# A change to a kernel

A Trainium2 kernel in Tile. Each change is traced through the code before it is run; then its result is given, and at the end why.

## The inputs

From the reference program:

~~~python
D_MODEL = 2048
BATCH = 1
SEQ = 256
DEPTH = 1
N_HEADS = 16
QK_NOPE_DIM = 128
ROPE_DIM = 64
V_HEAD_DIM = 128
Q_LORA_RANK = 512
KV_LORA_RANK = 512
MLA_WIDTH = N_HEADS * V_HEAD_DIM
CONV_WIDTH = D_MODEL
CONV_K = 3
ROPE_THETA = 10000.0
RMS_EPS = 1e-6
BLOCK_Q = 128
IN_SPLIT = [
    Q_LORA_RANK,
    KV_LORA_RANK,
    ROPE_DIM,
    MLA_WIDTH,
    CONV_WIDTH,
    CONV_WIDTH,
    CONV_WIDTH,
    CONV_WIDTH,
    D_MODEL,
    D_MODEL,
]
IN_TOTAL = sum(IN_SPLIT)
kernel_name = "hybrid_mla_shortconv_gated_merge"
_drawn_inputs = setup_inputs
def setup_inputs(seed: int = 0) -> dict:
    key = jax.random.key(seed)
    ks = jax.random.split(key, 16)
    f32 = jnp.float32
    def w(k, shape, fan_in):
        return jax.random.normal(k, shape, f32) * (fan_in ** -0.5)
    def gain(k, n):
        return 1.0 + 0.02 * jax.random.normal(k, (n,), f32)
    x = jax.random.normal(ks[0], (BATCH, SEQ, D_MODEL), f32)
    start = jax.random.randint(ks[1], (BATCH, 1), 0, 1024, dtype=jnp.int32)
    positions = start + jnp.arange(SEQ, dtype=jnp.int32)[None, :]
    return {
        "x": x,
        "positions": positions,
        "pre_norm_g": gain(ks[2], D_MODEL),
        "w_in": w(ks[3], (D_MODEL, IN_TOTAL), D_MODEL),
        "q_a_norm_g": gain(ks[4], Q_LORA_RANK),
        "w_q_b": w(ks[5], (Q_LORA_RANK, N_HEADS * (QK_NOPE_DIM + ROPE_DIM)), Q_LORA_RANK),
        "kv_a_norm_g": gain(ks[6], KV_LORA_RANK),
        "w_kv_b": w(ks[7], (KV_LORA_RANK, N_HEADS * (QK_NOPE_DIM + V_HEAD_DIM)), KV_LORA_RANK),
        "conv_w": w(ks[8], (CONV_K, CONV_WIDTH), CONV_K),
        "w_o_mla": w(ks[9], (MLA_WIDTH, D_MODEL), MLA_WIDTH),
        "w_o_conv": w(ks[10], (CONV_WIDTH, D_MODEL), CONV_WIDTH),
        "w_out": w(ks[11], (D_MODEL, D_MODEL), D_MODEL),
        "post_norm_g": gain(ks[12], D_MODEL),
    }
def setup_inputs(seed=0):
    import zlib
    import numpy as np
    out = dict(_drawn_inputs(seed))
    spreads = {}
    factors = {'q_a_norm_g': 8.0, 'kv_a_norm_g': 8.0, 'post_norm_g': 4.103}
    for name, (base, spread) in spreads.items():
        noise = np.random.default_rng([zlib.crc32(name.encode()), seed]).standard_normal(out[name].shape)
        drawn = base * np.exp(spread * noise) if base else spread * noise
        out[name] = __import__('jax').numpy.asarray(drawn.astype(out[name].dtype))
    for name, factor in factors.items():
        out[name] = (out[name] * factor).astype(out[name].dtype)
    return out
~~~

## The kernel

This version passes the check below. Parts that the changes do not touch are left out, as marked.

~~~python
import math
from contextlib import ExitStack
import numpy as np
import concourse.bass as bass
import concourse.tile as tile
from concourse import mybir
from concourse._compat import with_exitstack
from concourse.masks import make_causal_mask, make_identity
F32 = mybir.dt.float32
F32R = mybir.dt.float32r
I32 = mybir.dt.int32
AF = mybir.ActivationFunctionType
ALU = mybir.AluOpType
PSUM = bass.MemoryType.PSUM
P = 128
S = 256
NT = S // P
D = 2048
KD = D // P
H = 16
DN = 128
DR = 64
DV = 128
R = 512
KR = R // P
HG = 2
NG = H // HG
HV = 4
NV = H // HV
EPS = 1e-6
SCALE = 1.0 / math.sqrt(DN + DR)
MASKED = -3e38
UNIT = 2048
LINE = 32
HALF = UNIT // 2
SQ = S // 4
XW = S + R
PV = {}
_at = 0
for _name, _n in (
    ("pre_g", KD), ("q_g", KR), ("kv_g", KR),
    ("freq", 1), ("sign", 1),
):
    PV[_name] = (_at, _n)
    _at += _n
PV_N = _at
def _two_pi():
    from fractions import Fraction
    return Fraction("6.28318530717958647692528676655900576839433879875021164195")
def _parts_exact(bits, n):
    from fractions import Fraction
    x = _two_pi()
    out = []
    for _ in range(n):
        e = math.frexp(float(x))[1]
        q = Fraction(2) ** (e - bits)
        c = (x / q).__floor__() * q
        out.append(float(c))
        x -= c
    return out
FINE = _parts_exact(9, 7)
COARSE = _parts_exact(16, 3)
_terms = [(2.0**29 * c, 0, c) for c in FINE] + [(2.0**14 * c, 1, c) for c in FINE]
TERMS = [(w, c) for m, w, c in sorted(_terms, reverse=True) if m > 2.0**-29]
@with_exitstack
def tile_layer(ctx: ExitStack, tc: tile.TileContext, xw, x, pos, pvec, post_g, wc, wz, wcv, wkr, wqk, wqr, wv, cwr, wsq, out):
    nc = tc.nc
    def matmul(*a, **kw):
        return tc.keep_in_program_order(nc.tensor.matmul(*a, **kw))
    def transpose(*a):
        return tc.keep_in_program_order(nc.tensor.transpose(*a))
    const = ctx.enter_context(tc.tile_pool(name="const", bufs=1))
    top = ctx.enter_context(tc.tile_pool(name="top", bufs=1, side="right"))
    ssq = top.tile([P, NT, LINE // 2], F32, name="ssq")
    part = top.tile([P, LINE], F32, name="part")[:, :NT]
    row_s = [top.tile([P, LINE], F32, name=f"fss{t}")[:, :1] for t in range(NT)]
    row_r = [top.tile([P, LINE], F32, name=f"frr{t}")[:, :1] for t in range(NT)]
    top.tile([P, 184], F32, name="top_pad")
    wpool = ctx.enter_context(tc.tile_pool(name="wpool", bufs=1))
    psum = ctx.enter_context(tc.tile_pool(name="psum", bufs=1, space=PSUM))
    dram = ctx.enter_context(tc.tile_pool(name="dram", bufs=1, space=bass.MemoryType.DRAM))
    plan = []
    def add(ap, width=UNIT):
        plan.append((ap, width))
        return len(plan) - 1
    u_qa = [add(xw[i], 2 * XW) for i in range(KD // 2)]
    u_ckv = [add(wc[k]) for k in range(4)]
    u_kr = add(wkr, HALF)
    u_gate, u_head, u_grp = [[0] * 4 for _ in range(NV)], [[0] * 4 for _ in range(H)], {}
    made = {h: [] for h in range(H)}
    for h in range(H):
        g, second = divmod(h, HG)
        if g + 1 < NG:
            made[h].append(("a" if second else "r", g + 1))
    first = [("a", 0), ("r", 0), ("v", 0)]
    order = []
    for h in range(H):
        if h % HV == 0:
            order += [("z", 4 * (h // HV) + i) for i in range(2)]
            order += [("v", h // HV)] if h else []
            order += [("z", 4 * (h // HV) + i) for i in range(2, 4)]
        order += (first if h == 0 else []) + [(h, 0), (h, 1), (h, 2)] + made[h] + [(h, 3)]
    for i, j in order:
        if i == "z":
            u_gate[j // 4][j % 4] = add(wz[j // 4, j % 4])
        elif i in ("a", "r", "v"):
            u_grp[i, j] = add({"a": wqk, "r": wqr, "v": wv}[i][j], R if i == "r" else UNIT)
        else:
            u_head[i][j] = add(wcv[i, j])
    u_d = [[[add(wsq[n, c, k]) for k in range(4)] for n in range(4)] for c in range(4)]
    out_order = [(c, k) for c in range(2) for k in range(3)] + [(0, 3), (1, 3)]
    out_order += [(c, k) for c in (2, 3) for k in range(4)]
    u_out = {ck: add(wsq[4, ck[0], ck[1]]) for ck in out_order}
    raws, splits, early = {}, {}, {}
    done = {"raw": 0, "split": 0}
    def load_raw(i):
        ap, w = plan[i]
        t = early.get(i)
        if t is None:
            t = wpool.tile([P, UNIT], F32, name=f"raw{i}", tag="raw", bufs=3)
        cuts = {0: (S, XW, 2 * XW), 1: (0, XW, 2 * XW), 2: (0, XW, 2 * XW)}.get(i, (0, w))
        for a, b in zip(cuts[:-1], cuts[1:]):
            nc.sync.dma_start(out=t[:, a:b], in_=ap[:, a:b])
        raws[i] = t
        if i == u_ckv[1]:
            tc.keep_in_program_order(nc.sync.dma_start(out=x_tok, in_=x))
    def split_unit(i):
        t, w = raws.pop(i), plan[i][1]
        parts = []
        if i == u_kr:
            t = t[:, :w].rearrange("p (k c) -> p k c", k=KD)
            for h in range(2):
                both = wpool.tile([P, HALF], F32R, name=f"whi{i}_{h}", tag="whi", bufs=5)
                both = both[:, :].rearrange("p (k j c) -> p k j c", k=KD // 2, j=2)
                ks = slice(h * KD // 2, (h + 1) * KD // 2)
                split_act(both[:, :, 0], both[:, :, 1], t[:, ks])
                parts.append(both.rearrange("p k j c -> p k (j c)"))
            splits[i] = parts
            return
        if i <= u_qa[-1]:
            hi, lo = (wpool.tile([P, HALF], F32R, name=f"{o}{i}", tag=o, bufs=5) for o in ("whi", "wlo"))
            for j in range(2):
                k, o = 2 * i + j, j * XW
                src = x_first if k == 0 else t[:, o : o + S]
                split_scaled(x_both, src, k)
                split_act(hi[:, j * R : (j + 1) * R], lo[:, j * R : (j + 1) * R], t[:, o + S : o + XW], True)
            splits[i] = [(hi, lo)]
            return
        for h in range(0, w, HALF):
            n = min(HALF, w - h)
            if u_out[3, 0] <= i < u_out[3, 3]:
                hi, lo = (op.tile([P, HALF], F32R, name=f"w{o}{i}_{h}") for o in ("hi", "lo"))
            else:
                hi = wpool.tile([P, HALF], F32R, name=f"whi{i}_{h}", tag="whi", bufs=5)
                lo = wpool.tile([P, HALF], F32R, name=f"wlo{i}_{h}", tag="wlo", bufs=5)
            split_act(hi[:, :n], lo[:, :n], t[:, h : h + n])
            parts.append((hi, lo))
        splits[i] = parts
    def ahead(i, raw=3, split=1):
        while done["raw"] < min(i + raw, len(plan)):
            load_raw(done["raw"])
            done["raw"] += 1
        while done["split"] < min(i + 1 + split, len(plan)):
            while done["raw"] <= done["split"]:
                load_raw(done["raw"])
                done["raw"] += 1
            split_unit(done["split"])
            done["split"] += 1
    def take(i):
        ahead(i)
        parts = splits.pop(i)
        def piece(j, n):
            o = j * n
            h, o = o // HALF, o % HALF
            return parts[h][0][:, o : o + n], parts[h][1][:, o : o + n]
        return piece
    def bank(name, tag="mm", bufs=4):
        return psum.tile([P, 512], F32, name=name, tag=tag, bufs=bufs)
    def product(ps, a, b, first, last):
        (ah, al), (bh, bl) = a, b
        matmul(ps, ah, bh, start=first, stop=False)
        matmul(ps, ah, bl, start=False, stop=False)
        matmul(ps, al, bh, start=False, stop=last)
    def halves(blocks):
        for ps, w, both, first, _ in blocks:
            matmul(ps[:, :], w[0], both, start=first, stop=False)
        for ps, w, both, _, last in blocks:
            matmul(ps[:, :S], w[1], both[:, :S], start=False, stop=last)
    def split_act(hi, lo, src, keep=False):
        a = nc.scalar.activation(hi, src, AF.Copy)
        b = nc.vector.tensor_tensor(lo, src, hi.bitcast(F32), op=ALU.subtract)
        if keep:
            tc.keep_in_program_order(a)
            tc.keep_in_program_order(b)
    pv = const.tile([P, -(-PV_N // LINE) * LINE + S], F32, name="pv")
    nc.scalar.dma_start(out=pv[:, :], in_=pvec)
    x_first = pv[:, -(-PV_N // LINE) * LINE :]
    def col(name, k=0):
        o, _ = PV[name]
        return pv[:, o + k : o + k + 1]
    ident = const.tile([P, P], F32, name="ident")
    make_identity(nc, ident[:, :])
    ones = const.tile([P, P], F32, name="ones")
    nc.gpsimd.memset(ones[:, :], 1.0)
    mhalf = const.tile([P, 1], F32, name="mhalf")
    nc.gpsimd.memset(mhalf[:, :], -0.5)
    hpi = const.tile([P, 1], F32, name="hpi")
    nc.gpsimd.memset(hpi[:, :], math.pi / 2)
    warm = const.tile([P, 1], F32, name="warm")
    nc.scalar.activation(warm[:, :], mhalf[:, :], AF.Sigmoid)
    idle = bank("idle", tag="st", bufs=1)
    for _ in range(9):
        matmul(idle[:, :P], ones[:, :], ones[:, :], start=True, stop=True)
    const.tile([P, LINE - 8 + 112], F32, name="const_pad")
    cos_t = const.tile([P, S], F32, name="cos_t")
    sin_t = const.tile([P, S], F32, name="sin_t")
    r_x = const.tile([P, S], F32, name="r_x")
    r_both = const.tile([P, LINE], F32, name="r_both")
    r_col, r_sq = r_both[:, :NT], r_both[:, NT : 2 * NT]
    main = ctx.enter_context(ExitStack())
    hp = main.enter_context(tc.tile_pool(name="hp", bufs=1))
    x_both = hp.tile([P, KD, 2 * S], F32R, name="x_both")
    fstack = main.enter_context(ExitStack())
    fp = fstack.enter_context(tc.tile_pool(name="fp", bufs=1, side="right"))
    at_f = fp.tile([P, H, S], F32, name="at_f")
    cv_f = fp.tile([P, KD, S], F32, name="cv_f")
    bstack = main.enter_context(ExitStack())
    bp = bstack.enter_context(tc.tile_pool(name="bp", bufs=1, side="right"))
    qa = bp.tile([P, KR, 2 * S], F32R, name="qa")
    ckv = bp.tile([P, KR, 2 * S], F32R, name="ckv")
    kr = bp.tile([P, 2, S], F32R, name="kr")
    mask = bp.tile([P, 3 * P], F32, name="mask")
    nc.gpsimd.memset(mask[:, :], 0.0)
    for o in (0, 2 * P):
        make_causal_mask(nc, mask[:, o : o + P], mask_val=MASKED)
    lat_f = {n: at_f[:, 4 * i : 4 * i + 4, :].rearrange("p (t k) s -> p t (k s)", t=NT) for i, n in enumerate(("qa", "ckv"))}
    kr_f, kr_g = at_f[:, 8, :], at_f[:, 9, :]
    x_tok = cv_f[:, :, :].rearrange("p (t k) s -> p t (k s)", t=NT)
    n = 2 * XW // S
    for i, area in enumerate((cv_f[:, :n, :], cv_f[:, n : 2 * n, :], at_f[:, H - n :, :])):
        early[u_qa[3 + i]] = area.rearrange("p k s -> p (k s)")
    def temp(name, shape=(P, S), dt=F32, bufs=2, tag=None):
        tag, n = tag or name.rstrip("0123456789_"), shape[-1]
        if n % LINE == 0:
            return bp.tile(list(shape), dt, name=name, tag=tag, bufs=bufs)
        return bp.tile([P, -(-n // LINE) * LINE], dt, name=name, tag=tag, bufs=bufs)[:, :n]
    def turned(src, via, n):
        via = via[:, : P * n]
        v = via.rearrange("p (q k x) -> p q k x", q=4, k=n)
        nc.vector.transpose(v.rearrange("p q k x -> p k q x"), src)
        far = dram.tile([P, P * n], F32, name="far", tag=f"far{n}", bufs=4)
        def go():
            f = far[:, :].rearrange("(q y) (i m) -> i y q m", q=4, i=4)
            for i in range(4):
                m = via[32 * i : 32 * i + 32, :].rearrange("y (q m) -> y q m", q=4)
                tc.keep_in_program_order(nc.gpsimd.dma_start(out=f[i], in_=m))
        def come(dst):
            tc.keep_in_program_order(nc.gpsimd.dma_start(out=dst, in_=far[:, :]))
        return go, come
    def by_rows(t, n):
        return t.rearrange("p (i k x) -> p k i x", i=4, k=n)
    def quarters(t):
        return t.rearrange("p k (i x) -> p k i x", i=4)
    def split_scaled(dst, src, k):
        if k == 0:
            a = nc.vector.tensor_scalar(dst[:, k, :S], src, col("pre_g", k), None, op0=ALU.mult)
        else:
            a = nc.scalar.activation(dst[:, k, :S], src, AF.Copy, scale=col("pre_g", k))
        tc.keep_in_program_order(a)
        tc.keep_in_program_order(
            nc.vector.scalar_tensor_tensor(
                dst[:, k, S:], src, col("pre_g", k), dst[:, k, :S].bitcast(F32), op0=ALU.mult, op1=ALU.subtract
            )
        )
    def squares(name, chunks):
        ss = temp(f"ss_{name}", (P, NT), tag="rms_s")
        for t, (src, junk) in enumerate(chunks):
            a = nc.scalar.activation(junk, src, AF.Square, accum_out=ss[:, t : t + 1])
            if name == "x":
                tc.keep_in_program_order(a)
        return ss
    def inverse_root(r, v):
        tc.keep_in_program_order(
            nc.gpsimd.tensor_tensor(r, v, mhalf[:, :].to_broadcast([P, NT]), op=ALU.pow)
        )
# ... lines 286 to 297 left out
    def input_rows(dgs):
        rb = bank("rb", tag="st", bufs=1)
        for t in range(NT):
            matmul(rb[:, t * P : (t + 1) * P], ones[:, :], dgs[t][:, :], start=True, stop=True)
        nc.scalar.activation(r_x[:, :], rb[:, :S], AF.Copy)
    def whole(dst, ps):
        t = temp("half")
        nc.scalar.activation(t[:, :], ps[:, S:], AF.Copy)
        nc.vector.tensor_tensor(dst, ps[:, :S], t[:, :], op=ALU.add)
    def rows(dst):
        nc.vector.tensor_tensor(dst, dst, r_x[:, :], op=ALU.mult)
    def tables():
# ... lines 310 to 314 left out
        y, n1, n2, r = (temp(f"ta_{n}", (P, SQ), bufs=1) for n in "ymnr")
        def scale(*a, **kw):
            tc.keep_in_program_order(nc.gpsimd.tensor_scalar(*a, **kw))
        def minus(*a):
            tc.keep_in_program_order(nc.gpsimd.tensor_tensor(*a, op=ALU.subtract))
        tc.keep_in_program_order(nc.gpsimd.tensor_copy(y[:, :], pi[:, :]))
        scale(r[:, :], y[:, :], col("freq"), None, op0=ALU.mult)
        def less(r, n, c):
            scale(y[:, :], n[:, :], c, None, op0=ALU.mult)
            minus(r[:, :], r[:, :], y[:, :])
# ... lines 325 to 353 left out
    def rope(src, dst):
        a, b = temp("rp_a", bufs=1), temp("rp_b", bufs=1)
        nc.vector.tensor_tensor(a[:, :], src, cos_t[:, :], op=ALU.mult)
        for q in range(4):
            i, o = slice(32 * q, 32 * q + 32), slice(32 * (q ^ 1), 32 * (q ^ 1) + 32)
            nc.vector.tensor_tensor(b[o, :], src[i, :], sin_t[i, :], op=ALU.mult)
        nc.vector.tensor_tensor(dst, a[:, :], b[:, :], op=ALU.add)
    def latent_products(pss, k, w, wk):
        cols = [x_both[:, k, o : o + P] for o in (0, P, S, S + P)]
        wh, wl_ = w(wk, R)
        for i, ws, first, last in ((0, wh, True, False), (2, wh, False, False), (0, wl_, False, True)):
            for t in range(NT):
                matmul(
                    pss[t][:, :], cols[i + t], ws, start=first and k == 0, stop=last and k == KD - 1
                )
    def latent_norm(name, pss):
        f = lat_f[name]
        ss = squares(name, [(pss[t][:, :], f[:, t, :]) for t in range(NT)])
        v, r = temp(f"v_{name}", (P, NT), tag="rms_v"), temp(f"r_{name}", (P, NT), tag="rms_r")
        nc.vector.scalar_tensor_tensor(v[:, :], ss[:, :], 1.0 / R, r_sq[:, :], op0=ALU.mult, op1=ALU.mult)
        nc.vector.tensor_scalar(v[:, :], v[:, :], EPS, None, op0=ALU.add)
        inverse_root(r[:, :], v[:, :])
        nc.vector.tensor_tensor(r[:, :], r[:, :], r_col[:, :], op=ALU.mult)
        for t in range(NT):
            nc.scalar.activation(f[:, t, :], pss[t][:, :], AF.Copy, scale=r[:, t : t + 1])
    def latent_turn(name, both, g, tags):
        f = lat_f[name]
        for j2 in range(2):
# ... lines 382 to 413 left out
    ps = bank("kr")
# ... lines 415 to 422 left out
    def key_rope():
        rows(kr_f)
        rope(kr_f, kr_f)
        split_act(kr[:, 0, :], kr[:, 1, :], kr_f)
    def pair(name, shape, bufs=1):
        return [temp(f"{name}_{n}", shape, F32R, bufs, tag=f"{name}_{n}") for n in ("hi", "lo")]
    groups = {}
    def narrow(names, w, j, src):
        pss = [bank(n) for n in names]
        halves([
            (ps, w((j + i) * KR + k, P), src[:, k, :], k == 0, k == KR - 1)
            for i, ps in enumerate(pss) for k in range(KR)
        ])
        for ps in pss:
            f = temp("f")
            whole(f[:, :], ps)
            yield f
    def group_a(g):
        qn, kn = pair("qn", (P, HG, S)), temp("kn", (P, 2, HG, S), F32R, 1)
        w = take(u_grp["a", g])
        for n, src, hi, lo in (("qn", qa, qn[0], qn[1]), ("kn", ckv, kn[:, 0], kn[:, 1])):
            for j, f in enumerate(narrow([f"{n}{g}_{j}" for j in range(HG)], w, HG * (n == "kn"), src)):
                split_act(hi[:, j, :], lo[:, j, :], f[:, :])
        groups["a", g] = qn, kn
    def group_r(g):
        qr = temp("qr", (P, HG, S), F32R)
        (f,) = narrow([f"qr{g}"], take(u_grp["r", g]), 0, qa)
        rope(f[:, :], f[:, :])
        for j in range(HG):
            own, other = (slice(DR * i, DR * i + DR) for i in (j, 1 - j))
            split_act(qr[own, j, :], qr[other, j, :], f[own, :])
        groups["r", g] = qr
    def group_v(v):
        vv = pair("vv", (P, NT, HV * DV))
        w = take(u_grp["v", v])
        for t in range(NT):
            ps = bank(f"vv{v}_{t}")
            for k in range(KR):
                c = [ckv[:, k, o + t * P : o + (t + 1) * P] for o in (0, S)]
                product(ps[:, :], c, w(k, HV * DV), k == 0, k == KR - 1)
            split_act(vv[0][:, t, :], vv[1][:, t, :], ps[:, :])
        groups["v", v] = vv
    def make(i, j):
        {"a": group_a, "r": group_r, "v": group_v}[i](j)
# ... lines 467 to 471 left out
        mm = matmul
# ... lines 473 to 483 left out
        half = temp("sc_half", (P, P), bufs=1)
# ... lines 485 to 504 left out
        go, come = turned(p[:, :], temp("via", (P, 3 * P), bufs=1), 3)
        go()
        return p, lambda: come(p[:, :])
    def turn(p):
        pt = temp("pt", (P, 2, 3 * P), F32R, 1)
        hi, lo = (pt[:, j : j + 1, :].rearrange("p o (k q) -> p (o k) q", k=3) for j in range(2))
        split_act(quarters(hi), quarters(lo), by_rows(p[:, :], 3), True)
        return pt
# ... lines 513 to 517 left out
        both = o[:, :].rearrange("p (i q) -> p i q", i=2)
        mm = matmul
# ... lines 520 to 523 left out
        at = at_t[:, h // HV, :, :].rearrange("p t (i k x) -> p t i k x", i=4, k=HV)[:, :, :, j, :]
# ... lines 525 to 528 left out
    z_ps = {}
    def quarter(pss, w, i, between=None):
        for t in range(NT):
            if t and between:
                between()
            for k4 in range(4):
                k = 4 * i + k4
                a = [x_both[:, k, o + t * P : o + (t + 1) * P] for o in (0, S)]
                product(pss[t][:, :], a, w(k4, 512), k == 0, k == KD - 1)
    def gates(v, i, between=None):
        if i == 0:
            z_ps["now"] = [bank(f"z{v}_{t}") for t in range(NT)]
        quarter(z_ps["now"], take(u_gate[v][i]), i, between)
    def gates_done(v):
        for t in range(NT):
            ps, g, r = z_ps["now"][t], at_t[:, v, t, :], r_col[:, t : t + 1]
            nc.scalar.activation(g, ps[:, :], AF.Sigmoid, scale=r)
            nc.vector.scalar_tensor_tensor(g, ps[:, :], r, g, op0=ALU.mult, op1=ALU.mult)
    def gates_turn(v, t):
        g = at_t[:, v, t, :]
        go, come = turned(g, temp("cw", (P, 512), bufs=2), 4)
        go()
        return lambda: come(g)
    cv_t = cv_f[:, :, :].rearrange("p (j t k) s -> p j t (k s)", j=4, t=NT)
    cv_ps = {}
    def channels(h, i):
        if i == 0:
            cv_ps["now"] = [bank(f"cv{h}_{t}", tag="cv", bufs=2) for t in range(NT)]
        quarter(cv_ps["now"], take(u_head[h][i]), i)
        if i == 3:
            channels_done(*divmod(h, 4))
# ... lines 560 to 570 left out
    def channels_join(j, t):
        u, w = cv_t[:, j, t, :], cv_w[:, t, :]
        nc.vector.tensor_tensor(u, u, w, op=ALU.mult)
        via = temp("cw", (P, 512), bufs=2) if t else temp("mv2", (P, 512), bufs=1, tag="mv2x")
        go, come = turned(u, via, 4)
        go()
        return lambda: come(u)
    def taps(j, t):
        u, parts = cv_t[:, j, t, :], []
        def bring(dst, src):
            tc.keep_in_program_order(nc.gpsimd.dma_start(out=dst, in_=src))
# ... lines 582 to 589 left out
        def tap(d):
            cw = temp("cw", (P, 512), bufs=2)
            bring(cw[:, :], cwr[2 - d : 3 - d, 512 * j : 512 * (j + 1)].to_broadcast([P, 512]))
            return cw
        def join(dst, a, b, op):
            tc.keep_in_program_order(nc.vector.tensor_tensor(dst, a, b, op=op))
# ... lines 596 to 605 left out
    cv_w = bp.tile([P, NT, 512], F32, name="cv_w")
    tap, coming, ps_by_head = None, [], {}
    def arrive():
        coming.pop(0)()
    def score(h):
        ps_by_head[h], come = scores(h)
        coming.append(come)
    for h in range(H):
        v, at = divmod(h, HV)
# ... lines 615 to 617 left out
                    def turn_keys():
                        latent_turn("ckv", ckv, "kv_g", (("mm", 4), ("mm", 4)))
                        next(table_parts)
# ... lines 621 to 645 left out
        if at == 0:
            coming.append(gates_turn(v, 0))
        else:
            pt = turn(ps_by_head.pop(h - 1))
        channels(h, 1)
        if at == 0:
            arrive()
            coming.append(gates_turn(v, 1))
        else:
            values(h - 1, pt)
        if h == H - 2:
            score(h + 1)
        if at == 2 or h == H - 1:
            next(tap)
        if at and h < H - 1:
            arrive()
        channels(h, 2)
        if at == 0:
            arrive()
            if v:
                coming.append(channels_join(v - 1, 0))
        if at == 2 or h == H - 1:
            next(tap)
        for i in made[h]:
            make(*i)
        if h == H - 1:
            pt = turn(ps_by_head.pop(h))
        channels(h, 3)
        if at == 0:
# ... lines 675 to 680 left out
        if at == 3:
            coming.append(channels_join(v, 1))
        if at == 1:
            tap = taps(v, 1)
            next(tap)
        elif at == 3 and h + 1 < H or h == H - 2:
            tap = taps(v, 0)
            next(tap)
    coming.append(channels_join(3, 0))
    while coming:
        arrive()
    bstack.close()
    cp = main.enter_context(tc.tile_pool(name="cp", bufs=1))
    at_both = cp.tile([P, H, 2 * S], F32R, name="at_both")
    cv_both = cp.tile([P, KD, 2 * S], F32R, name="cv_both")
    dp = main.enter_context(tc.tile_pool(name="dp", bufs=1))
    def split_turned(src, both, c, t):
        ks, ts = slice(4 * c, 4 * c + 4), slice(t * P, (t + 1) * P)
        lo = slice(t * P + S, (t + 1) * P + S)
        split_act(quarters(both[:, ks, ts]), quarters(both[:, ks, lo]), by_rows(src, 4), True)
    def split_branch(i):
        for t in range(NT):
            split_turned(at_t[:, i, t, :], at_both, i, t)
    def split_channels(i):
        j, t = divmod(i, NT)
        split_turned(cv_t[:, j, t, :], cv_both, j, t)
    def tokens(c, n, cols):
        pss = [bank(f"sq{c}_{n}_{t}") for t in range(NT)]
        for kk in range(4):
            w = take(u_d[c][n][kk])
            if c == 0 and n == 0:
                split_branch(kk)
            if c == 0 and n in (1, 2):
                split_channels(4 * (n - 1) + kk)
            for t in range(NT):
                for k4 in range(4):
                    k = 4 * kk + k4
                    a = [cols[:, k, o + t * P : o + (t + 1) * P] for o in (0, S)]
                    product(pss[t][:, :], a, w(k4, 512), k == 0, k == KD - 1)
        return pss
    def wide(name, t, bufs=1):
        return dp.tile([P, 512], F32, name=f"{name}{t}", tag=f"{name}{t}", bufs=bufs)
    def features(c, m, m_both):
        for t in range(NT):
            split_turned(m[t][:, :], m_both, c, t)
    waiting = m_both = None
    for c in range(4):
        gates = []
        for n in range(2):
            pss = tokens(c, n, x_both)
            if waiting is not None:
                features(c - 1, waiting, m_both)
                waiting = None
            sg = []
            for t in range(NT):
                g = wide(f"sg{n}_", t)
                nc.scalar.activation(g[:, :], pss[t][:, :], AF.Sigmoid, scale=r_col[:, t : t + 1])
                sg.append(g)
            gates.append(sg)
        m = gates[0]
        pss = tokens(c, 2, at_both)
        if c == 0:
            fstack.close()
            merged_pool = ctx.enter_context(tc.tile_pool(name="merged_pool", bufs=1, side="right"))
            m_both = merged_pool.tile([P, KD, 2 * S], F32R, name="m_both")
        for t in range(NT):
            nc.vector.tensor_tensor(m[t][:, :], pss[t][:, :], m[t][:, :], op=ALU.mult)
        pss = tokens(c, 3, cv_both)
        steps = []
        for t in range(NT):
            y = gates[1][t]
            nc.vector.tensor_tensor(y[:, :], pss[t][:, :], y[:, :], op=ALU.mult)
            nc.vector.tensor_tensor(m[t][:, :], m[t][:, :], y[:, :], op=ALU.add)
            steps.append(turned(m[t][:, :], y[:, :], 4))
        for go, _ in steps:
            go()
        for t, (_, come) in enumerate(steps):
            come(m[t][:, :])
        waiting = m
    def out_product(ps, t, w, kk):
        ts = slice(t * P, (t + 1) * P)
        for k4 in range(4):
            k = 4 * kk + k4
            product(ps[:, :], (m_both[:, k, ts], m_both[:, k, t * P + S : (t + 1) * P + S]), w(k4, 512), k == 0, k == KD - 1)
    def out_products(pss, w, kk):
        for t in range(NT):
            out_product(pss[t], t, w, kk)
    pss = [[bank(f"out{c}_{t}") for t in range(NT)] for c in range(2)]
    for i, (c, kk) in enumerate(out_order[:3]):
        w = take(u_out[c, kk])
        if i == 2:
            features(3, waiting, m_both)
        out_products(pss[c], w, kk)
    main.close()
    op = ctx.enter_context(tc.tile_pool(name="op", bufs=1))
    xr = op.tile([P, NT, D], F32, name="xr")
    og = op.tile([P, NT, D], F32, name="og")
    gb = op.tile([P, D], F32, name="gb")
    nc.scalar.dma_start(out=gb[:, :], in_=post_g.to_broadcast([P, D]))
    nc.scalar.dma_start(out=xr[:, :, :], in_=x)
    def out_block(c, t, ps):
        cs = slice(512 * c, 512 * c + 512)
        junk = op.tile([P, 512], F32, name=f"junk{c}_{t}", tag="junk", bufs=2)
        nc.scalar.activation(junk[:, :], ps[:, :], AF.Square, accum_out=ssq[:, t, c : c + 1])
        og_now = nc.vector.tensor_tensor(og[:, t, cs], ps[:, :], gb[:, cs], op=ALU.mult)
        if c == 3:
            tc.keep_in_program_order(og_now)
            return row_norm(t)
    last = []
    def row_norm(t):
        ss, rr = row_s[t], row_r[t]
        nc.scalar.activation(ss[:, :], ssq[:, t, 3:4], AF.Sqrt, scale=1.0 / D, bias=part[:, t : t + 1])
        tc.keep_in_program_order(nc.vector.reciprocal(rr[:, :], ss[:, :]))
        return rr
    def finish(t, rr):
        for a, b in ((0, 256), (256, 512), (512, 1024), (1024, 1536), (1536, 2048)):
            cs = slice(a, b)
            nc.vector.scalar_tensor_tensor(
                og[:, t, cs], og[:, t, cs], rr[:, 0:1], xr[:, t, cs], op0=ALU.mult, op1=ALU.add
            )
            nc.sync.dma_start(out=out[t * P : (t + 1) * P, cs], in_=og[:, t, cs])
    for c, kk in out_order[3:6]:
        out_products(pss[c], take(u_out[c, kk]), kk)
    for c in range(3):
        if c == 2:
            pss.append([bank(f"out{c}_{t}") for t in range(NT)])
        for kk in range(4) if c == 2 else (3,):
            out_products(pss[c], take(u_out[c, kk]), kk)
        for t in range(NT):
            out_block(c, t, pss[c][t])
    nc.vector.reduce_sum(part[:, :], ssq[:, :, :3], axis=mybir.AxisListType.X)
    nc.vector.tensor_scalar(part[:, :], part[:, :], 1.0 / D, EPS, op0=ALU.mult, op1=ALU.add)
    pss = [bank(f"out3_{t}") for t in range(NT)]
    for t in range(NT):
        for kk in range(4):
            if t == 0:
                last.append(take(u_out[3, kk]))
            out_product(pss[t], t, last[kk], kk)
        finish(t, out_block(3, t, pss[t]))
def _cols(w):
    k, n = w.shape
    return np.ascontiguousarray(
        w.reshape(k // P, P, n // P, P).transpose(2, 1, 0, 3)
    ).reshape(n // P, P, k)
def _feat(v):
    return v.reshape(-1, P).T
def kernel(x, positions, pre_norm_g, w_in, q_a_norm_g, w_q_b, kv_a_norm_g, w_kv_b,
           conv_w, w_o_mla, w_o_conv, w_out, post_norm_g):
    import concourse.bacc as bacc
    from concourse.bass_utils import run_bass_kernel_spmd
    arr = lambda a: np.asarray(a)
    x, w_in, w_q_b, w_kv_b = arr(x), arr(w_in), arr(w_q_b), arr(w_kv_b)
    conv_w, w_o_mla, w_o_conv, w_out = arr(conv_w), arr(w_o_mla), arr(w_o_conv), arr(w_out)
    x2 = x.reshape(S, D)
    sizes = [R, R, DR, D, D, D, D, D, D, D]
    cuts = np.cumsum([0] + sizes)
    q_a, c_kv, k_r, z, c_in, b_g, c_g, z_c, g_m, g_c = (
        w_in[:, a:b] for a, b in zip(cuts[:-1], cuts[1:])
    )
    wq = w_q_b.reshape(R, H, DN + DR)
    wkv = w_kv_b.reshape(R, H, DN + DV)
    def grouped(w):
        w = _cols(np.ascontiguousarray(w).reshape(R, -1)).reshape(NG, -1, P, R)
        return np.ascontiguousarray(w.transpose(0, 2, 1, 3)).reshape(NG, P, -1)
    wv = np.ascontiguousarray(wkv[:, :, DN:]).reshape(KR, P, NV, HV * DV)
    wv = np.ascontiguousarray(wv.transpose(2, 1, 0, 3)).reshape(NV, P, -1)
    wqk = np.concatenate([grouped(wq[:, :, :DN]), grouped(wkv[:, :, :DN])], axis=2)
    freq = (10000.0 ** (-np.arange(0, DR, 2) / DR)).astype(np.float32)
    pv = np.zeros((P, PV_N), np.float32)
    cols = {
        "pre_g": _feat(arr(pre_norm_g)), "q_g": _feat(arr(q_a_norm_g)), "kv_g": _feat(arr(kv_a_norm_g)),
        "freq": np.tile(freq, 4)[:, None],
        "sign": np.repeat(np.array([1, -1, 1, -1], np.float32), 32)[:, None],
    }
    for name, (o, n) in PV.items():
        pv[:, o : o + n] = cols[name]
    xt = x2.T.reshape(KD, P, S)
    arrays = {
        "xw": np.concatenate([xt, q_a.reshape(KD, P, R)], axis=2).reshape(
            KD // 2, 2, P, XW
        ).transpose(0, 2, 1, 3).reshape(KD // 2, P, 2 * XW),
        "x": np.ascontiguousarray(x2.reshape(NT, P, D).transpose(1, 0, 2)),
        "pos": arr(positions).reshape(1, S),
        "pvec": np.concatenate([pv, np.zeros((P, -PV_N % LINE), np.float32), xt[0]], axis=1),
        "post_g": arr(post_norm_g).reshape(1, D),
        "wc": c_kv.reshape(4, 4, P, R).transpose(0, 2, 1, 3).reshape(4, P, UNIT),
        "wz": z.reshape(4, 4, P, 4, 512).transpose(3, 0, 2, 1, 4).reshape(4, 4, P, UNIT),
        "wcv": np.stack([
            w.reshape(4, 4, P, 4, 512).transpose(3, 0, 2, 1, 4).reshape(4, 4, P, UNIT)
            for w in (c_g, c_in, z_c, b_g)
        ], axis=1).reshape(H, 4, P, UNIT),
        "wkr": np.ascontiguousarray(k_r.reshape(KD, P, DR).transpose(1, 0, 2)).reshape(P, KD * DR),
        "wqk": np.ascontiguousarray(wqk),
        "wqr": grouped(wq[:, :, DN:]),
        "wv": wv,
        "cwr": np.ascontiguousarray(conv_w),
        "wsq": np.stack([
            w.reshape(4, 4, P, 4, 512).transpose(3, 0, 2, 1, 4).reshape(4, 4, P, UNIT)
            for w in (g_m, g_c, w_o_mla, w_o_conv, w_out)
        ]),
    }
    nc = bacc.Bacc("TRN2", target_bir_lowering=False, num_devices=1)
    ins, args = {}, []
    for name, a in arrays.items():
        ins[f"{name}_dram"] = a
        args.append(
            nc.dram_tensor(f"{name}_dram", a.shape, mybir.dt.from_np(a.dtype), kind="ExternalInput").ap()
        )
    args.append(nc.dram_tensor("out_dram", (S, D), F32, kind="ExternalOutput").ap())
    with tile.TileContext(nc, schedule_with_timeline_sim=True) as tc:
        tile_layer(tc, *args)
    r = run_bass_kernel_spmd(nc, [ins], core_ids=[0])
    return r.results[0]["out_dram"].reshape(1, S, D)
~~~

## The check

Each version is built for the chip and then run in the instruction-level simulator with its race detector on. The run must end, and the outputs must be finite and agree with the reference within bounds. A version can fail by a data race, a semaphore race, a deadlock, NaN or inf, wrong values, a read of memory that it has not written, or a refusal by the build. The simulator fills memory that was never written with NaN and refuses most reads of bytes that still belong to an earlier tile. Tile gives a tile its slot at its first write; tiles of one tag take their slots in the order in which the code first writes them, while other ready work may be reordered; a deadlock over slots is found when the kernel is built.

## Change 1, to the kernel above

~~~diff
--- before.py
+++ after.py
@@ -35,6 +35,8 @@
 HALF = UNIT // 2
 SQ = S // 4
 XW = S + R
+PAIRS = 3
+STEP = 4
 PV = {}
 _at = 0
 for _name, _n in (
@@ -63,7 +65,7 @@
 _terms = [(2.0**29 * c, 0, c) for c in FINE] + [(2.0**14 * c, 1, c) for c in FINE]
 TERMS = [(w, c) for m, w, c in sorted(_terms, reverse=True) if m > 2.0**-29]
 @with_exitstack
-def tile_layer(ctx: ExitStack, tc: tile.TileContext, xw, x, pos, pvec, post_g, wc, wz, wcv, wkr, wqk, wqr, wv, cwr, wsq, out):
+def tile_layer(ctx: ExitStack, tc: tile.TileContext, xw, x, pos, pvec, post_g, wc, wz, wcv, wkr, wqk, wqr, wv, cwr, wsq, wg, out):
     nc = tc.nc
     def matmul(*a, **kw):
         return tc.keep_in_program_order(nc.tensor.matmul(*a, **kw))
@@ -80,8 +82,8 @@
     psum = ctx.enter_context(tc.tile_pool(name="psum", bufs=1, space=PSUM))
     dram = ctx.enter_context(tc.tile_pool(name="dram", bufs=1, space=bass.MemoryType.DRAM))
     plan = []
-    def add(ap, width=UNIT):
-        plan.append((ap, width))
+    def add(ap, width=UNIT, kind="half"):
+        plan.append((ap, width, kind))
         return len(plan) - 1
     u_qa = [add(xw[i], 2 * XW) for i in range(KD // 2)]
     u_ckv = [add(wc[k]) for k in range(4)]
@@ -107,14 +109,16 @@
             u_grp[i, j] = add({"a": wqk, "r": wqr, "v": wv}[i][j], R if i == "r" else UNIT)
         else:
             u_head[i][j] = add(wcv[i, j])
-    u_d = [[[add(wsq[n, c, k]) for k in range(4)] for n in range(4)] for c in range(4)]
+    kinds = gate_kinds()
+    u_g = [[add(wg[n, b, i], kind=kinds[n, b][i][0]) for i in range(KD // 2)] for n in range(2) for b in range(2)]
+    u_d = [[[add(wsq[n, c, k], kind="whole") for k in range(4)] for c in range(4)] for n in range(2)]
     out_order = [(c, k) for c in range(2) for k in range(3)] + [(0, 3), (1, 3)]
     out_order += [(c, k) for c in (2, 3) for k in range(4)]
-    u_out = {ck: add(wsq[4, ck[0], ck[1]]) for ck in out_order}
+    u_out = {ck: add(wsq[2, ck[0], ck[1]], kind="whole") for ck in out_order}
     raws, splits, early = {}, {}, {}
     done = {"raw": 0, "split": 0}
     def load_raw(i):
-        ap, w = plan[i]
+        ap, w, _ = plan[i]
         t = early.get(i)
         if t is None:
             t = wpool.tile([P, UNIT], F32, name=f"raw{i}", tag="raw", bufs=3)
@@ -124,38 +128,57 @@
         raws[i] = t
         if i == u_ckv[1]:
             tc.keep_in_program_order(nc.sync.dma_start(out=x_tok, in_=x))
+    def slot(i, both=True):
+        hi = wpool.tile([P, UNIT], F32R, name=f"whi{i}", tag="whi", bufs=3)
+        return hi, wpool.tile([P, UNIT], F32R, name=f"wlo{i}", tag="wlo", bufs=3) if both else None
     def split_unit(i):
-        t, w = raws.pop(i), plan[i][1]
-        parts = []
+        t, (_, w, kind) = raws.pop(i), plan[i]
         if i == u_kr:
             t = t[:, :w].rearrange("p (k c) -> p k c", k=KD)
+            both, parts = slot(i, False)[0], []
             for h in range(2):
-                both = wpool.tile([P, HALF], F32R, name=f"whi{i}_{h}", tag="whi", bufs=5)
-                both = both[:, :].rearrange("p (k j c) -> p k j c", k=KD // 2, j=2)
-                ks = slice(h * KD // 2, (h + 1) * KD // 2)
-                split_act(both[:, :, 0], both[:, :, 1], t[:, ks])
-                parts.append(both.rearrange("p k j c -> p k (j c)"))
+                part = both[:, h * HALF : (h + 1) * HALF].rearrange("p (k j c) -> p k j c", k=KD // 2, j=2)
+                split_act(part[:, :, 0], part[:, :, 1], t[:, h * KD // 2 : (h + 1) * KD // 2])
+                parts.append(part.rearrange("p k j c -> p k (j c)"))
             splits[i] = parts
             return
         if i <= u_qa[-1]:
-            hi, lo = (wpool.tile([P, HALF], F32R, name=f"{o}{i}", tag=o, bufs=5) for o in ("whi", "wlo"))
+            hi, lo = slot(i)
             for j in range(2):
                 k, o = 2 * i + j, j * XW
                 src = x_first if k == 0 else t[:, o : o + S]
                 split_scaled(x_both, src, k)
                 split_act(hi[:, j * R : (j + 1) * R], lo[:, j * R : (j + 1) * R], t[:, o + S : o + XW], True)
-            splits[i] = [(hi, lo)]
+            splits[i] = hi, lo
             return
-        for h in range(0, w, HALF):
-            n = min(HALF, w - h)
-            if u_out[3, 0] <= i < u_out[3, 3]:
-                hi, lo = (op.tile([P, HALF], F32R, name=f"w{o}{i}_{h}") for o in ("hi", "lo"))
-            else:
-                hi = wpool.tile([P, HALF], F32R, name=f"whi{i}_{h}", tag="whi", bufs=5)
-                lo = wpool.tile([P, HALF], F32R, name=f"wlo{i}_{h}", tag="wlo", bufs=5)
-            split_act(hi[:, :n], lo[:, :n], t[:, h : h + n])
-            parts.append((hi, lo))
-        splits[i] = parts
+        if u_out[3, 0] <= i < u_out[3, 3]:
+            hi, lo = (op.tile([P, UNIT], F32R, name=f"w{o}{i}") for o in ("hi", "lo"))
+        else:
+            hi, lo = slot(i)
+        if kind == "pair":
+            splits[i] = split_pair(i, t, hi, lo)
+            return
+        n = HALF if kind == "half" else UNIT
+        for h in range(0, w, n):
+            e = min(h + n, w)
+            split_act(hi[:, h:e], lo[:, h:e], t[:, h:e])
+        splits[i] = hi, lo
+    def split_pair(i, t, hi, lo):
+        raw = t[:, :].rearrange("p (b c) -> p b c", b=4)
+        tf = d1.tile([P, 3, 512], F32, name=f"tf{i}", tag="tf", bufs=1)
+        thi, tlo = (d1.tile([P, 3, 512], F32R, name=f"t{o}{i}", tag=f"t{o}", bufs=1) for o in ("hi", "lo"))
+        tt = nc.vector.tensor_tensor
+        tt(tf[:, :2], raw[:, 1:3], raw[:, 0:1].to_broadcast([P, 2, 512]), op=ALU.subtract)
+        tt(raw[:, 0], raw[:, 2], tf[:, 0], op=ALU.add)
+        tt(tf[:, 2], raw[:, 3], raw[:, 0], op=ALU.subtract)
+        split_act(hi[:, :], lo[:, :], t[:, :])
+        split_act(thi[:, :, :], tlo[:, :, :], tf[:, :, :])
+        w = {}
+        for n, b in ((6, 0), (1, 1), (3, 2), (2, 3)):
+            w[n] = [a[:, b * 512 : (b + 1) * 512] for a in (hi, lo)]
+        for n, b in ((5, 0), (7, 1), (4, 2)):
+            w[n] = [a[:, b] for a in (thi, tlo)]
+        return w
     def ahead(i, raw=3, split=1):
         while done["raw"] < min(i + raw, len(plan)):
             load_raw(done["raw"])
@@ -169,10 +192,10 @@
     def take(i):
         ahead(i)
         parts = splits.pop(i)
+        if isinstance(parts, dict):
+            return parts
         def piece(j, n):
-            o = j * n
-            h, o = o // HALF, o % HALF
-            return parts[h][0][:, o : o + n], parts[h][1][:, o : o + n]
+            return tuple(a[:, j * n : (j + 1) * n] for a in parts)
         return piece
     def bank(name, tag="mm", bufs=4):
         return psum.tile([P, 512], F32, name=name, tag=tag, bufs=bufs)
@@ -218,7 +241,7 @@
     r_both = const.tile([P, LINE], F32, name="r_both")
     r_col, r_sq = r_both[:, :NT], r_both[:, NT : 2 * NT]
     main = ctx.enter_context(ExitStack())
-    hp = main.enter_context(tc.tile_pool(name="hp", bufs=1))
+    hp = ctx.enter_context(tc.tile_pool(name="hp", bufs=1))
     x_both = hp.tile([P, KD, 2 * S], F32R, name="x_both")
     fstack = main.enter_context(ExitStack())
     fp = fstack.enter_context(tc.tile_pool(name="fp", bufs=1, side="right"))
@@ -690,10 +713,11 @@
     while coming:
         arrive()
     bstack.close()
-    cp = main.enter_context(tc.tile_pool(name="cp", bufs=1))
-    at_both = cp.tile([P, H, 2 * S], F32R, name="at_both")
-    cv_both = cp.tile([P, KD, 2 * S], F32R, name="cv_both")
-    dp = main.enter_context(tc.tile_pool(name="dp", bufs=1))
+    sgp = main.enter_context(tc.tile_pool(name="sgp", bufs=1))
+    sg = sgp.tile([P, 2, NT, D], F32, name="sg")
+    dstack = main.enter_context(ExitStack())
+    d1 = dstack.enter_context(tc.tile_pool(name="d1", bufs=1))
+    at_both = m_both = x_both
     def split_turned(src, both, c, t):
         ks, ts = slice(4 * c, 4 * c + 4), slice(t * P, (t + 1) * P)
         lo = slice(t * P + S, (t + 1) * P + S)
@@ -704,58 +728,118 @@
     def split_channels(i):
         j, t = divmod(i, NT)
         split_turned(cv_t[:, j, t, :], cv_both, j, t)
+    xs = d1.tile([P, 4, PAIRS, 2, P], F32R, name="xs")
+    def token_sums():
+        both = x_both[:, :, :].bitcast(F32).rearrange("p (g k) c -> p g k c", k=STEP)[:, :2, :PAIRS]
+        xf = d1.tile([P, 2, PAIRS, S], F32, name="xf", tag="tf", bufs=1)
+        s = d1.tile([P, 4, PAIRS, P], F32, name="xsf", tag="thi", bufs=1)
+        tt = nc.vector.tensor_tensor
+        for g in range(2):
+            tt(xf[:, g], both[:, g, :, :S], both[:, g, :, S:], op=ALU.add)
+        a = [[xf[:, g, :, t * P : (t + 1) * P] for g in range(2)] for t in range(NT)]
+        tt(s[:, 0], a[1][0], a[1][1], op=ALU.add)
+        tt(s[:, 1], s[:, 0], a[0][0], op=ALU.subtract)
+        tt(s[:, 2], a[0][0], a[1][0], op=ALU.subtract)
+        tt(s[:, 3], a[0][1], s[:, 1], op=ALU.subtract)
+        for i in range(4):
+            split_act(xs[:, i, :, 0], xs[:, i, :, 1], s[:, i])
+    def side(n, j):
+        i = {5: 0, 6: 1, 7: 2, 3: 3}.get(n)
+        if i is not None:
+            return [xs[:, i, j, h] for h in range(2)]
+        k, t = {1: (j, 0), 2: (j + STEP, 0), 4: (j + STEP, 1)}[n]
+        return [x_both[:, k, o + t * P : o + (t + 1) * P] for o in (0, S)]
+    def wide(name):
+        return d1.tile([P, 512], F32, name=name, tag=name, bufs=1)
+    TAGS = {7: ("mm", 4), 5: ("mm", 4), 1: ("mm", 4), 6: ("mm", 4), 4: ("cv", 2), 2: ("cv", 2), 3: ("st", 1), 0: ("o", 1)}
+    def gate_block(n, b, last):
+        units, kinds = u_g[2 * n + b], gate_kinds()[n, b]
+        ps = {m: bank(f"g{n}{b}_{m}", *TAGS[m]) for m in TAGS}
+        begun = set()
+        ends = {}
+        for i, (kind, _) in enumerate(kinds):
+            for m in TAGS if kind == "pair" else ():
+                ends[m] = i
+            for m in (2, 3, 4, 0) if kind == "whole" else ():
+                ends[m] = i
+        last_pair = max(i for i, (kind, _) in enumerate(kinds) if kind == "pair")
+        def add_to(m, a, w, i, end):
+            product(ps[m][:, :], a, w, m not in begun, end and ends[m] == i)
+            begun.add(m)
+        for i, (kind, ks) in enumerate(kinds):
+            if last:
+                for v in {6: (0, 1), 7: (2,)}.get(i, ()):
+                    split_branch(v)
+            if n == b == i == 0:
+                token_sums()
+            w = take(units[i])
+            if kind == "pair":
+                for m in TAGS:
+                    if m:
+                        add_to(m, side(m, ks[0]), w[m], i, True)
+            else:
+                for m, t, half in ((2, 0, 0), (3, 0, 1), (4, 1, 0), (0, 1, 1)):
+                    for j, k in enumerate(ks):
+                        a = [x_both[:, k, o + t * P : o + (t + 1) * P] for o in (0, S)]
+                        add_to(m, a, w(2 * j + half, 512), i, j == len(ks) - 1)
+            if i == last_pair:
+                p1, p5 = wide("p1"), wide("p5")
+                u = d1.tile([P, 3, 512], F32, name="u", tag="u", bufs=1)
+                nc.scalar.activation(p1[:, :], ps[1][:, :], AF.Copy)
+                nc.scalar.activation(p5[:, :], ps[5][:, :], AF.Copy)
+                tt = nc.vector.tensor_tensor
+                tt(u[:, 0], ps[6][:, :], p1[:, :], op=ALU.add)
+                tt(u[:, 2], ps[7][:, :], u[:, 0], op=ALU.add)
+                tt(u[:, :2], u[:, 0::2], p5[:, :].rearrange("p (o c) -> p o c", o=1).to_broadcast([P, 2, 512]), op=ALU.subtract)
+        for m, t, half, other in ((2, 0, 0, p1[:, :]), (3, 0, 1, u[:, 0]), (4, 1, 0, u[:, 2]), (0, 1, 1, u[:, 1])):
+            o = 1024 * b + 512 * half
+            g = sg[:, n, t, o : o + 512]
+            tt(g, ps[m][:, :], other, op=ALU.add)
+            nc.scalar.activation(g, g, AF.Sigmoid, scale=r_col[:, t : t + 1])
+    for n in range(2):
+        for b in range(2):
+            gate_block(n, b, n == b == 1)
+    split_branch(3)
+    dstack.close()
+    cvp = main.enter_context(tc.tile_pool(name="cvp", bufs=1))
+    cv_both = cvp.tile([P, KD, 2 * S], F32R, name="cv_both")
     def tokens(c, n, cols):
         pss = [bank(f"sq{c}_{n}_{t}") for t in range(NT)]
         for kk in range(4):
-            w = take(u_d[c][n][kk])
-            if c == 0 and n == 0:
-                split_branch(kk)
-            if c == 0 and n in (1, 2):
-                split_channels(4 * (n - 1) + kk)
+            w = take(u_d[n][c][kk])
+            if n == 0 and c < 2:
+                split_channels(4 * c + kk)
             for t in range(NT):
                 for k4 in range(4):
                     k = 4 * kk + k4
                     a = [cols[:, k, o + t * P : o + (t + 1) * P] for o in (0, S)]
                     product(pss[t][:, :], a, w(k4, 512), k == 0, k == KD - 1)
         return pss
-    def wide(name, t, bufs=1):
-        return dp.tile([P, 512], F32, name=f"{name}{t}", tag=f"{name}{t}", bufs=bufs)
     def features(c, m, m_both):
         for t in range(NT):
-            split_turned(m[t][:, :], m_both, c, t)
-    waiting = m_both = None
+            split_turned(m[t], m_both, c, t)
+    def merged(n, c):
+        return [sg[:, n, t, 512 * c : 512 * c + 512] for t in range(NT)]
     for c in range(4):
-        gates = []
-        for n in range(2):
-            pss = tokens(c, n, x_both)
-            if waiting is not None:
-                features(c - 1, waiting, m_both)
-                waiting = None
-            sg = []
-            for t in range(NT):
-                g = wide(f"sg{n}_", t)
-                nc.scalar.activation(g[:, :], pss[t][:, :], AF.Sigmoid, scale=r_col[:, t : t + 1])
-                sg.append(g)
-            gates.append(sg)
-        m = gates[0]
-        pss = tokens(c, 2, at_both)
-        if c == 0:
+        pss = tokens(c, 0, at_both)
+        if c == 1:
             fstack.close()
-            merged_pool = ctx.enter_context(tc.tile_pool(name="merged_pool", bufs=1, side="right"))
-            m_both = merged_pool.tile([P, KD, 2 * S], F32R, name="m_both")
-        for t in range(NT):
-            nc.vector.tensor_tensor(m[t][:, :], pss[t][:, :], m[t][:, :], op=ALU.mult)
-        pss = tokens(c, 3, cv_both)
-        steps = []
-        for t in range(NT):
-            y = gates[1][t]
-            nc.vector.tensor_tensor(y[:, :], pss[t][:, :], y[:, :], op=ALU.mult)
-            nc.vector.tensor_tensor(m[t][:, :], m[t][:, :], y[:, :], op=ALU.add)
-            steps.append(turned(m[t][:, :], y[:, :], 4))
+        for t, m in enumerate(merged(0, c)):
+            nc.vector.tensor_tensor(m, pss[t][:, :], m, op=ALU.mult)
+    waiting = None
+    for c in range(4):
+        pss = tokens(c, 1, cv_both)
+        if waiting is not None:
+            features(c - 1, waiting, m_both)
+        m, ys, steps = merged(0, c), merged(1, c), []
+        for t, y in enumerate(ys):
+            nc.vector.tensor_tensor(y, pss[t][:, :], y, op=ALU.mult)
+            nc.vector.tensor_tensor(m[t], m[t], y, op=ALU.add)
+            steps.append(turned(m[t], y, 4))
         for go, _ in steps:
             go()
         for t, (_, come) in enumerate(steps):
-            come(m[t][:, :])
+            come(m[t])
         waiting = m
     def out_product(ps, t, w, kk):
         ts = slice(t * P, (t + 1) * P)
@@ -817,11 +901,26 @@
                 last.append(take(u_out[3, kk]))
             out_product(pss[t], t, last[kk], kk)
         finish(t, out_block(3, t, pss[t]))
+def gate_kinds():
+    pairs = [("pair", (k, k + STEP)) for k in range(PAIRS)]
+    paired = {k for _, ks in pairs for k in ks}
+    rest = [k for k in range(KD) if k not in paired]
+    plain = [("whole", ks) for ks in zip(rest[::2], rest[1::2])]
+    alternate = []
+    for i, pair in enumerate(pairs):
+        alternate += [pair, plain[i]]
+    alternate += plain[PAIRS:]
+    late = [plain[-1]] + [u for u in alternate if u != plain[-1]]
+    return {(n, b): late if n == b == 0 else alternate for n in range(2) for b in range(2)}
 def _cols(w):
     k, n = w.shape
     return np.ascontiguousarray(
         w.reshape(k // P, P, n // P, P).transpose(2, 1, 0, 3)
     ).reshape(n // P, P, k)
+def _gate_unit(w, kind, ks):
+    a, b = (w[k] for k in ks)
+    order = ((a, 1), (a, 0), (b, 1), (b, 0)) if kind == "pair" else ((a, 0), (a, 1), (b, 0), (b, 1))
+    return np.concatenate([m[:, half] for m, half in order], axis=1)
 def _feat(v):
     return v.reshape(-1, P).T
 def kernel(x, positions, pre_norm_g, w_in, q_a_norm_g, w_q_b, kv_a_norm_g, w_kv_b,
@@ -855,6 +954,7 @@
     for name, (o, n) in PV.items():
         pv[:, o : o + n] = cols[name]
     xt = x2.T.reshape(KD, P, S)
+    kinds = gate_kinds()
     arrays = {
         "xw": np.concatenate([xt, q_a.reshape(KD, P, R)], axis=2).reshape(
             KD // 2, 2, P, XW
@@ -876,10 +976,14 @@
         "cwr": np.ascontiguousarray(conv_w),
         "wsq": np.stack([
             w.reshape(4, 4, P, 4, 512).transpose(3, 0, 2, 1, 4).reshape(4, 4, P, UNIT)
-            for w in (g_m, g_c, w_o_mla, w_o_conv, w_out)
+            for w in (w_o_mla, w_o_conv, w_out)
         ]),
+        "wg": np.stack([
+            np.stack([_gate_unit(w.reshape(KD, P, 2, 2, 512)[:, :, b], *u) for u in kinds[n, b]])
+            for n, w in enumerate((g_m, g_c)) for b in range(2)
+        ]).reshape(2, 2, KD // 2, P, UNIT),
     }
-    nc = bacc.Bacc("TRN2", target_bir_lowering=False, num_devices=1)
+    nc = bacc.Bacc("TRN2", target_bir_lowering=False, num_devices=1, dynamic_dma_scratch_size=4096)
     ins, args = {}, []
     for name, a in arrays.items():
         ins[f"{name}_dram"] = a
~~~

### Trace

1. Hunks in order.
 - Constants `PAIRS = 3`, `STEP = 4`; new argument `wg`.
 - `plan` entries gain a kind; `u_g` (4 lists of 8 units) replaces the gate part of `u_d`; `u_d` is now [n][c][k] with n in 0..1; `u_out` reads `wsq[2]`.
 - Tags `whi`/`wlo`: 5 slots of 4096 B become 3 of 8192 B. `split_pair` is new, with tags `tf`, `thi`, `tlo` in `d1`.
 - `take` returns a dict or a slicer.
 - `hp` moves from `main` to `ctx`.
 - `cp`, `dp` and `merged_pool` go; `sgp`, `d1`, `cvp` come; `at_both = m_both = x_both`.
 - `token_sums`, `side`, `gate_block` use PSUM tags mm, cv, st, o.
 - The merge loops are reordered.
 - Host: `gate_kinds`, `_gate_unit`, `wg`; scratch size 4096.

2. Unit lists. `rest` = 3,7,8..15 and `plain` = (3,7),(8,9),(10,11),(12,13),(14,15). `alternate` = pair(0,4),(3,7),pair(1,5),(8,9),pair(2,6),(10,11),(12,13),(14,15): eight units, matching `KD // 2`. `late` starts with (14,15), and its last pair is at i=5. Each k occurs once. `wg` stacks 4 lists of 8 arrays [P,2048] and reshapes to (2,2,8,P,2048); `arrays` puts it after `wsq`, as the argument list does. Plan order equals take order: u_g in (n,b), u_d n=0 for all c, then n=1, then out.

3. Could a pair be split before `d1` exists? The last head take splits one unit further, which is `u_g[0][0]`. `late` makes that a "whole" unit using wpool alone. The first pair is split inside `take(units[0])`, after `token_sums()`. After the final block the next unit is `u_d[0][0][0]`, "whole", so `dstack.close()` precedes no later use of `d1`.

4. The algebra. Pair data are blocks B12, B11, B22, B21. `tf[:, :2]` = B11-B12, B22-B12. `raw[:, 0]` = B22+B11-B12 (T2). `tf[:, 2]` = B21-T2. Thus 5 holds -T1, 7 holds T3, 4 holds -T4, 6 holds T2, and 1, 3, 2 hold B11, B22, B21. Sides: s0=A21+A22, s1=s0-A11, s2=A11-A21, s3=A12-s1; `side` gives A11, A12, A22 for 1, 2, 4. Epilogue: u0=P6+P1; u2=P7+u0; subtracting the negated P5 makes u0=U2+P5 and u1=U3+P5. Outputs: C11=P2+P1; C12=P3+u0; C21=(-P4)+u2; C22=u1 plus the plain part in bank 0. Every sign agrees with the Winograd form.

5. Does `tt(u[:, :2], u[:, 0::2], ...)` spoil its own input? Index 0 reads and writes the same element; index 1 reads u2 and writes u1. u2 is never written, and u0 only after its own read. The Trainium skill gives `tensor_tensor` no two-port mode, so the half-split overlap hazard does not arise. All operands start at partition 0.

6. Plain parts: the slicer takes `2 * j + half`, and data order is (a,0),(a,1),(b,0),(b,1). Targets (2,t0,h0), (3,t0,h1), (4,t1,h0), (0,t1,h1) agree with `g = sg[:, n, t, o : o + 512]`, o=1024b+512half. Four (b,half) values fill 2048 columns, so `merged` reads only written bytes.

7. PSUM. mm 4 + cv 2 + st 1 + o 1 = 8 banks. Lines of `values` that create `o` are partly left out; the printed tags leave one bank, and nothing printed shows another tag in it. Each product has its own bank; `begun` gives one start each. Stops: 7,5,1,6 at the last pair (i=4, or 5 in block 00), 2,3,4,0 at the last unit. Epilogue reads of 1,5,6,7 follow the last pair. Each vector add has one PSUM input, as `p1` and `p5` are copied out first: legal by the PSUM page's one-tensor-input rule.

8. Slots between blocks. Block 01 first writes 7,5,1,6, freed by copies in block 00 that depend only on finished matmuls; then 4 and 2, freed by the final adds. No matmul of block 01 feeds those adds. `u`, `p1`, `p5` have one slot and are next written at the next block's last pair. `thi`/`tlo`: in block 01 the pair at i=2 is split in `take(units[1])`, behind the pair matmuls of i=0. No cycle. `xf` and `xsf` come first in `tf` and `thi`, and are read to the end in `token_sums`.

9. Three weight slots: `take(i)` splits i+1, so i-1, i, i+1 fit. For u_qa the count drops from 5 to 3; any left-out further look-ahead cannot be judged, yet a split waits only on matmuls of older units. At the end u_out[3,0..2] sit in `op`, whose pool exists when u_out[3,0] is split in the take of u_out[2,3]; only u_out[3,3] holds a wpool slot through both t.

10. Is x_both overwritten while gates read it? In block 11, i=6 calls `split_branch(0)`, `split_branch(1)`, writing k=0..7, read last at i=4. i=7 writes k=8..11, read at i=3 and i=5. Remaining reads are k=12,13 at i=6 and 14,15 at i=7; `split_branch(3)` follows the loop. `xs` was filled in block 00. Tile orders write after read. Kept ACT/DVE splits wait only for earlier matmuls.

11. Second overwrite: `features` writes x_both only in the n=1 loop, after all four `tokens(c, 0, at_both)`. Features 0, 1, 2 follow tokens 1, 2, 3; feature 3 comes at out i=2, while out units before it use kk 0..2, hence k<12. `split_channels` 0..7 complete in c=0,1, then `fstack.close()`; cv_both is wholly written before n=1. `hp` in `ctx` outlives `main.close()`.

12. Space in bytes per partition, gate phase: const 6016, top 1504, wpool 24576+49152=73728, x_both 32768, fp 32768, sg 32768: 179552. d1: xs 12288, tf/thi/tlo 18432, p1/p5 4096, u 6144 = 40960. Sum 220512. Active 229376 minus 4096 = 225280: about 4600 free. With cvp: 212320. Output phase: 114016 + 94208 = 208224. In the bp phase growth is 8192 against 12288 released. As a test of the count, the old merge phase is 212320 under about 212,800.

13. Is a 4096 scratch enough for gpsimd DMAs? The printed `go` moves 32×4 runs of 512 B per call, about 8 per engine; `come` 128 rows. These are small counts; the left-out ones are unseen, and the Trainium skill does not say how the builder checks this size.

14. Dict and kr paths: `isinstance(parts, dict)` catches only pairs; kr still stores two [P,8,128] views covering its whole tile. R-wide units read only 512 written columns.

15. No fault found. The riskiest new access is the reuse of x_both for `at_both`, closed by `{6: (0, 1), 7: (2,)}` against the unit order; next is the margin of about 4600 B. The forecast is a pass, the residual doubt lying in the eighth bank and the smaller scratch.

Verdict before the run: it passes the check (chance of passing: 82 in 100).

### Result

The version passed the check. It also gave the right result on a Trainium2 chip.

## Why change 1 passed

A near version deadlocked:

~~~text
DeadlockException: Deadlock detected!
Tile raw119_5505 (needed by I-5506, InstDMACopy from kernel.py::127) is waiting for a slot of tag 'raw' of pool 'wpool' (bufs=3); all of that tag's slots are held by raw116_5413, raw117_5440, raw118_5478.
Tile xsf_5398 (needed by I-5403, InstTensorTensor from kernel.py::742) is waiting for a slot of tag 'thi' of pool 'd1' (bufs=1); all of that tag's slots are held by thi114_5364.
Tile tf116_5444 (needed by I-5447, InstTensorTensor from kernel.py::171) is waiting for a slot of tag 'tf' of pool 'd1' (bufs=1); all of that tag's slots are held by xf_5397.
[cut]
~~~

From that version to this one:

~~~diff
--- before.py
+++ after.py
@@ -771,4 +771,6 @@
                 for v in {6: (0, 1), 7: (2,)}.get(i, ()):
                     split_branch(v)
+            if n == b == i == 0:
+                token_sums()
             w = take(units[i])
             if kind == "pair":
@@ -781,6 +783,4 @@
                         a = [x_both[:, k, o + t * P : o + (t + 1) * P] for o in (0, S)]
                         add_to(m, a, w(2 * j + half, 512), i, j == len(ks) - 1)
-            if n == b == i == 0:
-                token_sums()
             if i == last_pair:
                 p1, p5 = wide("p1"), wide("p5")
~~~

The easiest place to break is the pair of one-slot tags shared by `token_sums` and `split_pair`: `xf` uses `tag="tf"`, `xsf` uses `tag="thi"`, both `bufs=1`. Now `token_sums()` stands before `take(units[i])`, so `xf` and `xsf` are first written ahead of any pair's tiles, need only x_both, and are released once `xs` is split. Unit 113, split ahead by the last head's take, is `plain[-1]`, kind "whole", and touches no `d1` tile.

In the near version `take(units[0])` comes first. Its `ahead` splits unit 114, a pair, so `thi114` takes the slot. The message says `xsf_5398` waits for `thi114_5364`. That slot is freed only by unit 114's products, and the first of them, m=7, multiplies `xs` by `thi`; `xs` comes from `xsf`. That closes the cycle. The other two waits follow: `xf` cannot be released before `xsf` is written, so `tf116` stalls; and `raw119` finds its slots held by units 116, 117 and 118, with the split of 116 needing `tf116` (likely chain for the raw slots).

The rule, first writes of one tag in code order and a slot given at first write, comes from the check's statement. The message and the two positions of the call agree with it.

The trace in hindsight. The forecast was right. Step 8 decided it ("`xf` and `xsf` come first in `tf` and `thi`"), with step 3 placing the first pair split after `token_sums()`. Step 1 lists `token_sums` and `side` as users of PSUM tags: only `gate_block` takes banks. Step 8, "7,5,1,6, freed by copies": only 1 and 5 are copied; 6 and 7 are freed by vector adds. Step 11, "out units before it use kk 0..2": only kk 0 and 1 come before `features(3, waiting, m_both)`; kk 2 follows it. That call also lies outside the n=1 loop, to which the step first confines `features`. Step 13, "512 B per call": 384 B where n=3, and the 32×4 runs are one of the four DMAs that each call of `go` issues. The sums of step 12 recount to the same bytes. The pass settles the eighth PSUM bank, the margin of about 4600 B and the smaller scratch. Steps 7, 9 and 13 leaned in part on left-out lines.

To carry over. When a one-time helper borrows a `bufs=1` tag from a routine run ahead by a prefetch, check that its tiles are first written before the prefetch fills that tag, if the prefetched tile's consumer needs the helper's result.
